# A change to a kernel

A Trainium2 kernel in raw Bass. Each change is traced through the code before it is run; then its result is given, and at the end why.

## The inputs

From the reference program:

~~~python
D_MODEL = 2048
BATCH = 1
SEQ = 256
DEPTH = 1
GRID_W = 64
N_META = 16
EPS = 1e-6
NEG_INF = -1e30
NA_HEADS = 8
NA_HEAD_DIM = 128
NA_WIN_ROWS = 8
NA_WIN_COLS = 16
NA_COL_BLOCK = 16
NA_KEY_COLS = NA_COL_BLOCK + NA_WIN_COLS
MLA_HEADS = 8
MLA_Q_RANK = 512
MLA_KV_RANK = 256
MLA_NOPE_DIM = 128
MLA_ROPE_DIM = 64
MLA_V_DIM = 128
MLA_QK_DIM = MLA_NOPE_DIM + MLA_ROPE_DIM
ROPE_THETA = 10000.0
Q_BLOCK = 128
D_FF = 5632
CONV_W = 3
NA_WIDTH = NA_HEADS * NA_HEAD_DIM
MLA_WIDTH = MLA_HEADS * MLA_V_DIM
D_MIX = NA_WIDTH + MLA_WIDTH
IN_COLS = 3 * NA_WIDTH + MLA_Q_RANK + MLA_KV_RANK + MLA_ROPE_DIM
IN_SPLITS = [NA_WIDTH, 2 * NA_WIDTH, 3 * NA_WIDTH, 3 * NA_WIDTH + MLA_Q_RANK, 3 * NA_WIDTH + MLA_Q_RANK + MLA_KV_RANK]
HEAD_DIM = 128
MOBA_HEADS = 8
MOBA_BLOCK = 256
MOBA_TOPK = 3
MOBA_Q_CHUNK = 32
SB_HEADS = 8
SB_Q_BLOCK = 128
POOL_WINDOWS = (2, 4, 8, 16)
POOL_GROUPS = len(POOL_WINDOWS)
POOL_GROUP = 256
POOL_WIDTH = POOL_GROUP * POOL_GROUPS
N_BRANCH = 3
def setup_inputs(seed=0):
    out = dict(first_inputs(seed))
    for name, value in second_inputs(seed + 1).items():
        if name != "x":
            out[name + "_2"] = value
    return out
def setup_inputs(seed=0):
    import zlib
    import numpy as np
    out = dict(_drawn_inputs(seed))
    spreads = {}
    factors = {'conv_b': 8.0,
     'norm_mix_2': 6.208,
     'norm_ffn_2': 17.829,
     'pool_scale_2': 8.0,
     'norm_final_2': 7.919,
     'rel_bias_2': 4.884}
    for name, (base, spread) in spreads.items():
        noise = np.random.default_rng([zlib.crc32(name.encode()), seed]).standard_normal(out[name].shape)
        drawn = base * np.exp(spread * noise) if base else spread * noise
        out[name] = __import__('jax').numpy.asarray(drawn.astype(out[name].dtype))
    for name, factor in factors.items():
        out[name] = (out[name] * factor).astype(out[name].dtype)
    return out
~~~

## The kernel

This version passes the check below. Parts that the changes do not touch are left out, as marked.

~~~python
from contextlib import ExitStack
import numpy as np
import concourse.bass as bass
from concourse import mybir
F32 = mybir.dt.float32
F32R = mybir.dt.float32r
ACT = mybir.ActivationFunctionType
ALU = mybir.AluOpType
AX_X = mybir.AxisListType.X
P = 128
D = 2048
DB = D // P
# ... lines 13 to 26 left out
FFB = FF // P
# ... lines 28 to 31 left out
NA_WIDE = 216
ROPE = 64
# ... lines 34 to 37 left out
GC = 512
CE = 1024
RING = 4
# ... lines 41 to 44 left out
CF = FFB // 2
# ... lines 46 to 61 left out
def chunks_behind(at, j=0):
    return at.n + j if isinstance(at, At) else at.i * at.chunks + (at.first.n + j)
def groups_behind(at, per, j=0):
# ... lines 65 to 75 left out
def build(nc, hT, wts, vecs, ident, ones, tril, triu, cos_sin, na_bias, moba_bias,
          inv_count, final_row, out):
    NCH = wts.shape[0]
    with ExitStack() as ctx:
        def sb(name, shape, dt=F32):
            return ctx.enter_context(nc.sbuf_tensor(name, shape, dt))
        def sem(name):
            return ctx.enter_context(nc.semaphore(name))
# ... lines 84 to 89 left out
        whi = sb("whi", [P, RING, CE], F32R)
        wlo = sb("wlo", [P, RING, CE], F32R)
# ... lines 92 to 106 left out
        def at(name, offset, shape, dt=F32):
# ... lines 108 to 153 left out
        bias = at("bias", 26112, [P, 3, NA_WIDE])
        bias2 = at("bias2", T0 + 4352, [P, 2, SEQ])
        acts = at("acts", 0, [P, 2, FFB, SEQ], F32R)
        acth, actl = acts[:, 0], acts[:, 1]
# ... lines 158 to 181 left out
        ms = at("ms", T0 - 4 * DB * SEQ, [P, 2, DB, SEQ], F32R)
        mh, ml = ms[:, 0], ms[:, 1]
        def over_x(name, offset, shape):
            return nc.alloc_sbuf_tensor_at(name, shape, F32, offset=x_base + 4 * offset)
        y = over_x("y", 0, [P, 2, D])
        gain_row = over_x("gain_row", 2 * D, [P, D])
        y_sq = over_x("y_sq", 3 * D, [P, 2, GC])
# ... lines 189 to 194 stand in the diff
        kpe_g = quad_b[0:ROPE, 3, :]
        raw_landed = [sem(f"raw_landed{s}") for s in range(RING)]
        hi_ready, lo_ready = sem("hi_ready"), sem("lo_ready")
        chunk_used = sem("chunk_used")
        block_done = sem("block_done")
        bank_free = sem("bank_free")
        group_out = sem("group_out")
        vec_landed, consts_landed, eps_ready = sem("vec_landed"), sem("consts_landed"), sem("eps_ready")
        gains_landed, ones_landed = sem("gains_landed"), sem("ones_landed")
        half_hi_ready = sem("half_hi_ready")
        pair_landed = [sem(f"pair_landed{b}") for b in range(DB // 2)]
        warm_ready = sem("warm_ready")
        cq_scaled = sem("cq_scaled")
        xh_ready = sem("xh_ready")
        sq_ready, sq_used = sem("sq_ready"), sem("sq_used")
        x_ready = sem("x_ready")
        ss_ready, ss_sum, rs_ready = sem("ss_ready"), sem("ss_sum"), sem("rs_ready")
        lat_hi, lat_ready, lat_sum, lat_rs = sem("lat_hi"), sem("lat_ready"), sem("lat_sum"), sem("lat_rs")
        lat_added = sem("lat_added")
        silu_in, silu_out = sem("silu_in"), sem("silu_out")
        act_hi, act_ready, act_turned = sem("act_hi"), sem("act_ready"), sem("act_turned")
        bias_landed, bias_free = sem("bias_landed"), sem("bias_free")
        tables_landed = sem("tables_landed")
        pool_step, pool_ready = sem("pool_step"), sem("pool_ready")
        tri_ready = sem("tri_ready")
        root_sum = sem("root_sum")
        yb_hi, yb_ready = sem("yb_hi"), sem("yb_ready")
# ... lines 222 to 227 stand in the diff
        SB = {s: sem(f"sb_{s}") for s in ("copy", "z", "zs", "ln", "sp", "sh", "sl", "cum", "u", "exp", "a", "pv", "out", "done")}
        class Att:
            def __init__(self, kind, rows, tiles, keys, key_rows, scale, sx, pt, vt, osq, small, ss, windows=None):
                self.sx, self.pt, self.vt, self.osq, self.small, self.ss = sx, pt, vt, osq, small, ss
                self.kind, self.rows, self.tiles, self.keys, self.scale = kind, rows, tiles, keys, scale
                self.nq = rows * tiles
                windows = windows or [(0, (t + 1) * rows if kind == "moba" else keys) for t in range(tiles)]
# ... lines 235 to 262 left out
        AT_IN2 = AT_DOWN.past(4 * CF, 4)
# ... lines 264 to 271 left out
        AT_END = AT_DOWN2.past(4 * CF, 4)
# ... lines 273 to 279 left out
        assert AT_END.n + RING == NCH
# ... lines 281 to 283 left out
            return ap.rearrange("p (r c) -> p c r", r=ROWS)
        def in_columns(ap):
            return ap.rearrange("p (c r) -> p c r", r=ROWS)
        def both_ends(ap):
            return ap.rearrange("p (b m) -> p b m", m=META)[:, ::NA_KEYS // META - 1, :]
        def twice(ap):
            return ap.unsqueeze(1).to_broadcast([P, 2, META])
        def flat(ap):
# ... lines 292 to 297 stand in the diff
            return acc[rows, ob, first:first + n].rearrange("p (a s) -> p s a", s=2)
        def pooled(g, ob):
            return aux[:, 2 * g + ob // 2, ob % 2 * SEQ:(ob % 2 + 1) * SEQ]
        def in_order(ap):
            return ap.rearrange("p (a s) -> p s a", s=2)
        def both_parts(ob):
            return acc[:, ob, 0:2 * SEQ].rearrange("p (k a s) -> p s a k", k=2, s=2)
        def weights_in_turn(ap):
            return ap.rearrange("p (s a) -> p a s", s=2)
# ... lines 307 to 309 left out
        def token_values(t):
            return acc[:, token_bank(t), 0:GC].rearrange("p (e d s) -> p s e d", s=2, e=2)
        def is_rope_keys(at, j):
            return isinstance(at, At) and at.n + j == KPE_CHUNK
        def rope_keys(slot):
            return raw[:, slot, :].rearrange("p (k c) -> p k c", c=ROPE)
        block = ctx.enter_context(nc.Block())
        @block.sync
        def _(sp):
            def load(n, slot):
                sp.dma_start(raw[:, slot, :], wts[bass.ds(n, 1)].rearrange("c p f -> p (c f)"))\
                    .then_inc(raw_landed[slot], 16)
            def load_pair(b):
                sp.dma_start(h[:, 2 * b:2 * b + 2, :], hT[:, 2 * b:2 * b + 2, :]).then_inc(pair_landed[b], 16)
            sp.dma_start(vec[:, 0:DB], vecs[:, 0:DB]).then_inc(gains_landed, 16)
# ... lines 325 to 334 left out
            sp.wait_ge(lo_ready, 1)
# ... lines 336 to 338 left out
            sp.wait_ge(lo_ready, 2)
            load(5, 1)
            sp.wait_ge(lo_ready, 3)
            load(6, 2)
            sp.dma_start(ones_s[:], ones).then_inc(ones_landed, 16)
            sp.wait_ge(lo_ready, 4)
            load(7, 3)
            sp.dma_start(vec[:, DB:NVEC], vecs[:, DB:NVEC]).then_inc(vec_landed, 16)
            for dst, src in ((ident_s[:], ident), (tab[:, 0:2, :], cos_sin)):
                sp.dma_start(dst, src).then_inc(consts_landed, 16)
            with sp.Fori(2, NCH // RING) as i:
# ... lines 350 to 360 stand in the diff
            pool.dma_start(triu_s[:], triu).then_inc(tables_landed, 16)
            pool.dma_start(invc[:], inv_count).then_inc(tables_landed, 16)
            pool.wait_ge(chunk_used, AT_QKV.n)
            pool.sem_inc(bias_free, 1)
            with pool.Fori(0, HEADS) as i:
                pool.wait_ge(bias_free, i + 1)
                pool.dma_start(bias[0:QR], na_bias[bass.ds(i, 1)].rearrange("h q t k -> (h q) t k"))\
                    .then_inc(bias_landed, 16)
            pool.wait_ge(chunk_used, AT_IN2.n + 1)
# ... lines 370 to 383 left out
            for g, w in enumerate(WINDOWS):
                u = qkvu[:, 6 * HEADS + 2 * g:6 * HEADS + 2 * g + 2, :]
                src, step = u, 1
                while step < w:
                    dst = pool_b[:] if step in (2, 8) else pool_a[:]
                    then(pool.tensor_copy(dst[:, :, 0:step], src[:, :, 0:step]))
                    then(pool.tensor_tensor(dst[:, :, step:SEQ], src[:, :, step:SEQ], src[:, :, 0:SEQ - step], ALU.add))
# ... lines 391 to 399 left out
            pool.wait_ge(chunk_used, AT_DOWN2.n)
            pool.dma_start(gain_row[:], final_row).then_inc(row_landed, 16)
        @block.scalar
        def _(act):
            def high_part(at, j):
                j += AHEAD
                act.wait_ge(raw_landed[slot_of(at, j)], loads_of_slot(at, j) * 16)
                if not (isinstance(at, At) and at.n + j < RING):
                    act.wait_ge(chunk_used, chunks_behind(at, j - RING + 1))
                if is_rope_keys(at, j):
                    act.activation(kpe_w[:, :, 0:ROPE], rope_keys(slot_of(at, j)), ACT.Copy).then_inc(hi_ready, 1)
                    return
                act.activation(whi[:, slot_of(at, j), :], raw[:, slot_of(at, j), :], ACT.Copy).then_inc(hi_ready, 1)
# ... lines 413 to 415 left out
            def inv_rms(dst, src, n_features, wait, wait_n, done):
                act.wait_ge(wait, wait_n)
                act.activation(dst, src, ACT.Ln, scale=1.0 / n_features, bias=eps_s[:, 0:1])
                act.drain()
                act.activation(dst, dst, ACT.Exp, scale=-0.5).then_inc(done, 1)
            def residual(at, b0, gain, cols, dst_cols, chunks, evicted, done=2):
# ... lines 422 to 424 left out
                for ob in range(4):
                    act.activation(xh[:, bass.ds(b0 + ob, 1), dst_cols], h[:, bass.ds(b0 + ob, 1), cols],
                                   ACT.Copy, scale=vec[:, bass.ds(b0 + (VEC[gain] + ob), 1)]).then_inc(xh_ready, 1)
                n = cols.stop - cols.start
                act.activation(quad_b[:, :, 0:n], h[:, bass.ds(b0, 4), cols], ACT.Square).then_inc(sq_ready, 1)
            def exponentials(a, hd):
                act.wait_ge(a.s["sx"], hd + 1)
                src = aux if a is MLA else a.sx
                for t in range(a.tiles):
                    n = a.spans[t]
                    last = act.activation(a.sx[0:a.rows, t, 0:n], src[0:a.rows, t, 0:n], ACT.Exp,
                                          bias=a.small[0:a.rows, 0, t:t + 1], scale=1.0,
                                          accum_out=a.small[0:a.rows, 1, t:t + 1])
                last.then_inc(a.s["exp"], 1)
            def copy_transposed(a, hd):
                act.wait_ge(a.s["pt"], hd + 1)
                r = a.kt[0][2]
                if a is not MOBA:
                    act.activation(a.pt[0:r, 0:2, 0:a.nq], aux[0:r, 0:2, 0:a.nq], ACT.Copy).then_inc(a.s["ptc"], 1)
# ... lines 444 to 447 left out
            def copy_values_transposed(a):
                r, r2 = a.kt[0][2], a.kt[2][2]
                if a is NA:
                    act.activation(flat(a.vt), aux[:, 3, 0:3 * P], ACT.Copy).then_inc(a.s["vt"], 1)
                    return
                act.activation(flat(a.vt[0:r, 0:2, :]), aux[0:r, 3, 0:2 * P], ACT.Copy)
                act.activation(a.vt[0:r2, 2, :], aux[0:r2, 3, 2 * P:3 * P], ACT.Copy).then_inc(a.s["vt"], 1)
            def outputs(a, hd, dst, gain):
# ... lines 456 to 462 left out
                act.activation(a.osq[:], aux[:, 3, 0:NQ], ACT.Square).then_inc(a.s["out"], 1)
            def mla_squares(hd):
                if hd == 0:
                    act.wait_ge(bank_free, 4 + 4 * (AT_KVUP.g + 1))
                act.activation(sq2[:, 0, :], flat(qnope[:, bass.ds(hd, 1), :]), ACT.Square)
                act.activation(sq2[:, 1, :], flat(knope[:, bass.ds(hd, 1), :]), ACT.Square).then_inc(MLA.s["sqn"], 1)
                if hd == 0:
                    act.wait_ge(bank_free, 4 + 4 * (AT_KVUP.g + 3))
# ... lines 471 to 481 left out
            def na_squares(hd):
                act.wait_ge(bank_free, 4 + 4 * (AT_QKV.g + 3 * (hd // 4) + 2))
                act.activation(sq2_na[:], qkv[:, 0:2 * HEADS, :].rearrange("p (s e) n -> p s e n", e=HEADS)
                               [:, :, hd, :], ACT.Square).then_inc(NA.s["sq"], 1)
            def na_values(hd):
                act.wait_ge(bank_free, 4 + 4 * (AT_QKV.g + 3 * (hd // 4) + 3))
                v = qkv[:, 2 * HEADS + hd, :]
                act.activation(in_columns(vc_na[:, META:L]), by_column(v[:, META:L]), ACT.Copy)
                act.activation(both_ends(vc_na[:, 0:NA_KEYS]), twice(v[:, 0:META]), ACT.Copy).then_inc(NA.s["vc"], 1)
# ... lines 491 to 501 left out
            def squares_of(q):
                act.activation(squares[:, 4 * q:4 * q + 4, :], h[:, 4 * q:4 * q + 4, :], ACT.Square).then_inc(sq_ready, 1)
# ... lines 504 to 521 left out
            for ob in range(4):
                if ob < 3:
                    act.wait_ge(block_done, ob + 1)
                else:
                    act.wait_ge(chunk_used, CD)
                act.activation(halves(quad_a[:, ob, Q0:L]), bank(ob, NQ), ACT.Copy).then_inc(bank_free, 1)
            high_part(AT_CKV, 0)
            inv_rms(rstd[:], aux[:, 3, 0:L], D, ss_sum, 1, rs_ready)
            def latent(at, k0, blocks, gain, c0):
                act.wait_ge(bank_free, groups_behind(at, 4, 4 + 4))
# ... lines 532 to 660 left out
            for k in range(3):
# ... lines 662 to 673 left out
                act.activation(quad_b[:, :, 0:SEQ], h[:, 4 * k:4 * k + 4, META:L], ACT.Square).then_inc(sq_ready, 1)
# ... lines 675 to 686 left out
            def values_by_token(at, dst):
                act.wait_ge(block_done, groups_behind(at, 3, 1))
                for t in range(2):
                    if t == 1:
                        act.wait_ge(chunk_used, chunks_behind(at, CD))
                    act.activation(dst[:, :, t * P:(t + 1) * P].rearrange("p (s e) d -> p s e d", e=2), token_values(t),
                                   ACT.Copy, scale=roots[:, t:t + 1]).then_inc(bank_free, 2)
# ... lines 694 to 698 left out
            def moba_head(at, i, by_token):
# ... lines 700 to 702 left out
                for j in range(CD):
# ... lines 704 to 708 left out
                    elif j == 5:
                        act.wait_ge(MOBA.s["pv"], i + 1)
                        act.activation(flat(yah[:, bass.ds(i, 1), :]), aux[:, 3, 0:SEQ], ACT.Copy).then_inc(MOBA.s["out"], 1)
# ... lines 712 to 716 left out
            def gates_by_token(at, func=ACT.Sigmoid):
                act.wait_ge(bank_free, groups_behind(at, 4, 4))
                act.wait_ge(block_done, groups_behind(at, 3, 1))
                for t in range(2):
                    if t == 1:
                        act.wait_ge(chunk_used, chunks_behind(at, CD))
                    act.activation(gate_s[:, t, :], acc[:, t, 0:GC], func, scale=roots[:, t:t + 1])\
                        .then_inc(bank_free, 2)
# ... lines 725 to 727 left out
            act.activation(tril_r[:], tril_s[:], ACT.Copy).then_inc(tri_ready, 1)
            with act.Fori(0, 4) as i:
                at = Turn(AT_MERGEA, i, CD + CH, 2)
                for j in range(CD + CH):
# ... lines 732 to 738 left out
                    if step == 0:
                        act.wait_ge(SB["zs"], hd + 1)
                        act.activation(sbl[:], sbz[:], ACT.Abs)
                        act.drain()
                        act.activation(sbl[:], sbl[:], ACT.Exp, scale=-1.0)
                        act.drain()
                        act.activation(sbl[:], sbl[:], ACT.Ln, bias=1.0).then_inc(SB["ln"], 1)
# ... lines 746 to 748 left out
                    elif step == 5:
                        act.wait_ge(SB["pv"], hd + 1)
                        act.activation(flat(ych[:, bass.ds(hd, 1), :]), aux[:, 3, 0:SEQ], ACT.Copy).then_inc(SB["out"], 1)
# ... lines 752 to 754 left out
                    if j in (2, CD):
                        act.wait_ge(SB["sp"], hd + 1)
                        act.activation(sbsh[:], sbs[:], ACT.Copy).then_inc(SB["sh"], 1)
# ... lines 758 to 770 left out
            for g in range(2):
                high_part(AT_MERGEB, g)
                act.wait_ge(chunk_used, AT_POOL.n + g + 1)
                for ob in range(4):
                    k = VEC["pool_scale"] + 4 * g + ob
                    last = act.activation(halves(ybh[:, 4 * g + ob, :]), in_order(pooled(g, ob)), ACT.Copy, scale=vec[:, k:k + 1])
# ... lines 777 to 779 left out
            with act.Fori(0, 3) as i:
# ... lines 781 to 783 left out
                act.activation(mh[:, bass.ds(i * 4, 4), :], turned[:], ACT.Copy).then_inc(m_hi, 1)
# ... lines 785 to 787 left out
            for b in range(2):
                last = act.activation(mh[:, 12 + 2 * b:14 + 2 * b, :].rearrange("p e n -> p (e n)"), aux[:, b, 0:2 * SEQ], ACT.Copy)
# ... lines 790 to 799 left out
            def turned_high(i):
                act.wait_ge(act_turned, i + 1)
                act.activation(acth[:, bass.ds(i * 4, 4), :], turned[:], ACT.Copy).then_inc(act_hi, 1)
# ... lines 803 to 813 left out
            def square_sums(t, k):
                act.wait_ge(bank_free, 4 + 4 * (AT_DOWN2.g + k) + 2 * (t + 1))
                return act.activation(y_sq[:, t, :], y[:, t, k * GC:(k + 1) * GC], ACT.Square, accum_out=sq_sums[:, t, k:k + 1])
            for k in range(4):
                at = AT_DOWN2.past(k * CF, k)
                if k:
                    high_parts(at, 3)
                    for t in range(2):
                        last = square_sums(t, k - 1)
                    last.then_inc(y_squared, 1)
                if k == 0:
# ... lines 825 to 842 stand in the diff
                j += AHEAD
                dve.wait_ge(hi_ready, chunks_behind(at, j + 1))
                if is_rope_keys(at, j):
                    dve.tensor_tensor(kpe_w[:, :, ROPE:2 * ROPE], rope_keys(slot_of(at, j)),
                                      kpe_w[:, :, 0:ROPE].bitcast(F32), ALU.subtract).then_inc(lo_ready, 1)
                    return
                dve.tensor_tensor(wlo[:, slot_of(at, j), :], raw[:, slot_of(at, j), :],
                                  whi[:, slot_of(at, j), :].bitcast(F32), ALU.subtract).then_inc(lo_ready, 1)
# ... lines 851 to 853 left out
            def wait_block(at, chunks, k):
                if k < 3:
                    dve.wait_ge(block_done, groups_behind(at, 3, k + 1))
                else:
                    dve.wait_ge(chunk_used, chunks_behind(at, chunks))
            def times_rms(at, chunks, dst, cols, scale=None, order=range(4)):
                scale = rstd if scale is None else scale
                n = cols.stop - cols.start
                for k, ob in enumerate(order):
                    wait_block(at, chunks, k)
                    dve.tensor_tensor(halves(dst(ob)), bank(ob, n), halves(scale[:, cols]), ALU.mult)\
                        .then_inc(bank_free, 1)
            def sum_parts(at, chunks, dst, ahead=None):
                for ob in range(4):
                    wait_block(at, chunks, ob)
                    dve.tensor_reduce(halves(flat(dst[:, ob:ob + 1, :])), both_parts(ob), AX_X, ALU.add)\
                        .then_inc(bank_free, 1)
                if ahead:
                    low_part(*ahead)
                dve.drain()
# ... lines 874 to 885 left out
            def add_squares(n):
                for half in (2, 1):
                    dve.tensor_tensor(quad_b[:, 0:half, 0:n], quad_b[:, 0:half, 0:n], quad_b[:, half:2 * half, 0:n], ALU.add)
                    dve.drain()
                return dve.tensor_tensor(ss[:, L - n:L], ss[:, L - n:L], quad_b[:, 0, 0:n], ALU.add)
            def residual(at, b0, chunks, gain, cols, dst_cols, xh0, sq0, scale=None, done=2):
                low_parts(at, chunks - (scale is not None), done)
                n = cols.stop - cols.start
                following = shifted(at, chunks, 1)
                if scale is not None:
                    for ob in range(4):
# ... lines 897 to 899 left out
                        dve.tensor_tensor(halves(quad_a[:, ob, 0:n]), bank(ob, n), halves(scale[:, 0:n]), ALU.mult)\
                            .then_inc(bank_free, 1)
                    low_part(following, 0)
                    dve.drain()
# ... lines 904 to 906 left out
                dve.tensor_tensor(hq, hq, quad_a[:, :, 0:n], ALU.add).then_inc(group_out, 1)
# ... lines 908 to 916 left out
            def scaled_scores(a, hd, bias=None, bias_ready=None):
# ... lines 918 to 928 left out
                dve.drain()
# ... lines 930 to 932 left out
            def probabilities(a, hd):
# ... lines 934 to 936 left out
                dve.drain()
# ... lines 938 to 945 left out
            def outputs(a, hd, hi, lo, gain):
# ... lines 947 to 956 left out
                dve.tensor_tensor(a.ss[:, Q0:L], a.ss[:, Q0:L], a.osq[:], ALU.add).then_inc(a.s["done"], 1)
            def rotate(dst, src, step):
                if step != 1:
                    dve.drain()
# ... lines 961 to 974 left out
            def add_query_rope_squares(hd):
                dve.wait_ge(MLA.s["sq"], hd + 1)
                dve.tensor_tensor(sq2[0:ROPE, 0, :], sq2[0:ROPE, 0, :], sqr[:], ALU.add).then_inc(MLA.s["sqa"], 1)
# ... lines 978 to 985 left out
            def mla_rope_normed(hd):
                dve.tensor_tensor(krt[:], kpe, sq2[0:ROPE, 1, :], ALU.mult)
                dve.drain()
# ... lines 989 to 1010 left out
            dve.drain()
            dve.sem_inc(bank_free, 4)
# ... lines 1013 to 1016 left out
            def fold_squares(pair):
# ... lines 1018 to 1020 left out
                dve.drain()
# ... lines 1022 to 1107 left out
            for j in range(6 * CD):
# ... lines 1109 to 1113 left out
                def evict_group():
                    if j % CD == CD - 1:
                        half, part = divmod(j // CD, 3)
                        c0 = 0 if part else Q0
# ... lines 1118 to 1320 left out
            def branch_by_token(gate_at, dst):
                at = shifted(gate_at, CD, 1)
                for t in range(2):
                    if t == 0:
                        dve.wait_ge(block_done, groups_behind(at, 3, 1))
                    else:
                        dve.wait_ge(chunk_used, chunks_behind(at, CH))
                    dve.wait_ge(bank_free, groups_behind(gate_at, 4, 4 + 2 * (t + 1)))
                    dve.tensor_tensor(dst(t), acc[:, 2 + t, 0:GC], gate_s[:, t, :], ALU.mult).then_inc(bank_free, 2)
# ... lines 1330 to 1335 left out
            with dve.Fori(0, 4) as i:
                start = Turn(AT_MERGEA, i, CD + CH, 2)
                for j in range(CD + CH):
# ... lines 1339 to 1346 left out
                    elif step == 1:
                        dve.wait_ge(SB["ln"], hd + 1)
                        dve.scalar_tensor_tensor(sbs[:], sbz[:], 0.0, sbl[:], ALU.max, ALU.add)
                        dve.drain()
                        for c in (0, 2 * P):
                            last = dve.tensor_tensor(sbs[:, c:c + P], sbs[:, c:c + P], triu_s[:], ALU.mult)
                        last.then_inc(SB["sp"], 1)
                        dve.scalar_tensor_tensor(sbz[:], sbz[:], 0.0, sbl[:], ALU.min, ALU.subtract)
                        dve.drain()
# ... lines 1356 to 1367 left out
            def merge_group(at, i, dst):
# ... lines 1369 to 1371 left out
                dve.drain()
# ... lines 1373 to 1391 left out
            with dve.Fori(0, 3) as i:
                at = Turn(AT_MERGEB.past(CD + CH, 2), i, CD + CH, 2)
                dve.drain()
# ... lines 1395 to 1416 left out
            def products_by_token(at):
# ... lines 1418 to 1420 left out
                for t in range(2):
                    if t == 0:
                        dve.wait_ge(block_done, groups_behind(up, 3, 1))
                    else:
                        dve.wait_ge(chunk_used, chunks_behind(up, CD))
                    dve.wait_ge(bank_free, groups_behind(at, 4, 4 + 2 * (t + 1)))
                    dve.scalar_tensor_tensor(gated[:, t, :], acc[:, 2 + t, 0:GC], roots[:, t:t + 1], gate_s[:, t, :],
                                             ALU.mult, ALU.mult).then_inc(bank_free, 2)
                low_part(following, 1)
                dve.drain()
            def turned_parts(at, i):
# ... lines 1432 to 1438 left out
                dve.tensor_tensor(actl[:, bass.ds(i * 4, 4), :], turned[:], acth[:, bass.ds(i * 4, 4), :].bitcast(F32),
# ... lines 1440 to 1451 left out
            def add_product(k, t):
                at = AT_DOWN2.past(k * CF, k)
                if t == 0:
                    dve.wait_ge(block_done, groups_behind(at, 3, 1))
                else:
                    dve.wait_ge(chunk_used, chunks_behind(at, CF))
                yk = halves(y[:, t, k * GC:(k + 1) * GC])
                dve.tensor_tensor(yk, in_order(acc[:, 2 * t + k % 2, 0:GC]), yk, ALU.add).then_inc(bank_free, 2)
            def times_g(k):
                dve.wait_ge(y_squared, k + 1)
                yk = y[:, :, k * GC:(k + 1) * GC]
                return dve.tensor_tensor(yk, yk, gain_row[:, k * GC:(k + 1) * GC].unsqueeze(1).to_broadcast([P, 2, GC]), ALU.mult)
            for k in range(4):
                at = AT_DOWN2.past(k * CF, k)
                for j in range(0 if k else 6, CF if k < 3 else CF - AHEAD):
                    if k or j >= CD:
                        low_part(at, j)
                    if k and j == 0:
                        dve.drain()
                        for t in range(2):
                            add_product(k - 1, t)
                    if k and j == 19:
                        if k == 1:
                            dve.wait_ge(row_landed, 16)
                        last = times_g(k - 1)
                        if k < 3:
                            last.then_inc(y_times_g, 1)
                    first = 3 if k else 6
                    if first <= j < first + 16:
                        turn_h(k, j - first)
# ... lines 1482 to 1494 stand in the diff
                slot = slot_of(at, j)
                pe.wait_ge(lo_ready, chunks_behind(at, j + 1))
                for ob in range(4):
                    if halfway and ob == 2:
                        halfway()
                    if j == 0:
                        pe.wait_ge(bank_free, groups_behind(at, 4, ob + 1))
                    for t in range(2):
                        c = t * GC + ob * P
                        kt = 2 * j + t
                        def low():
                            return pe.matmul(acc[:, ob, 0:SEQ], wlo[:, slot, c:c + P], x_hi(kt), start=False, stop=False)
                        def high(first, final):
                            return pe.matmul(acc[:, ob, 0:2 * SEQ], whi[:, slot, c:c + P], x(kt), start=first, stop=final)
# ... lines 1509 to 1516 left out
                last.then_inc(chunk_used, 1)
            def token_chunk(at, j, chunks, x, pair=None, halfway=None, free=(0, None)):
                slot = slot_of(at, j)
                pe.wait_ge(lo_ready, chunks_behind(at, j + 1))
                for t in range(2):
                    if halfway and t == 1:
                        halfway()
                    if j == 0 and pair is None:
                        pe.wait_ge(bank_free, groups_behind(at, 4, token_bank(t) + 1))
                    elif j == 0 and free[t] is not None:
                        pe.wait_ge(bank_free, groups_behind(at, 4, free[t]))
                    dst = acc[:, token_bank(t) if pair is None else 2 * pair + t, 0:GC]
                    cols = slice(t * P, (t + 1) * P)
                    for k in range(2):
                        kt = 2 * j + k
                        hi, lo = (weights_in_turn(w[:, slot, k * GC:(k + 1) * GC]) for w in (whi, wlo))
                        pe.matmul(dst, x[:, 0, kt, cols], hi, start=kt == 0, stop=False)
                        pe.matmul(dst, x[:, 1, kt, cols], hi, start=False, stop=False)
                        last = pe.matmul(dst, x[:, 0, kt, cols], lo, start=False, stop=kt == 2 * chunks - 1)
                    if j == chunks - 1 and t == 0:
                        last.then_inc(block_done, 3)
                last.then_inc(chunk_used, 1)
            def chunk(at, j, chunks, x_hi, x_lo, n, blocks=4, width=P, row=GC, per_chunk=2, halfway=None, last_order=None):
                slot = slot_of(at, j)
                pe.wait_ge(lo_ready, chunks_behind(at, j + 1))
                for k, ob in enumerate(last_order if last_order and j == chunks - 1 else range(blocks)):
                    if halfway and ob == 2:
                        halfway()
                    if j == 0:
                        pe.wait_ge(bank_free, groups_behind(at, 4, ob + 1))
                    dst = acc[:, ob, 0:n]
                    for t in range(per_chunk):
                        c = t * row + ob * width
                        hi, lo = whi[:, slot, c:c + width], wlo[:, slot, c:c + width]
# ... lines 1551 to 1556 left out
                last.then_inc(chunk_used, 1)
# ... lines 1558 to 1607 left out
            def both(t, first=0):
                cols = slice(first, first + SEQ)
# ... lines 1610 to 1615 left out
            def by_pass(j):
                slot, x_hi, x_lo = j % RING, xtail(xh), xtail(xl)
# ... lines 1618 to 1625 left out
                if j < 2:
                    pe.wait_ge(half_hi_ready, j + 1)
                    if j == 0:
                        pe.wait_ge(bank_free, 4)
# ... lines 1630 to 1633 left out
                if j < CD - 1:
                    one_pass(whi, x_lo, (0, 1))
                    pe.wait_ge(lo_ready, j + 1)
                    one_pass(wlo, x_hi, (0, 1)).then_inc(chunk_used, 1)
# ... lines 1638 to 1642 left out
                last.then_inc(chunk_used, 1)
# ... lines 1644 to 1654 left out
            pe.wait_ge(bank_free, groups_behind(AT_CKV, 4, 4))
# ... lines 1656 to 1662 left out
            last.then_inc(chunk_used, 1)
# ... lines 1664 to 1815 left out
            pe.wait_ge(bank_free, 4 * AT_MERGEA.g + 1)
            with pe.Fori(0, 4) as i:
                start = Turn(AT_MERGEA, i, CD + CH, 2)
                for j in range(CD + CH):
# ... lines 1820 to 1838 left out
                    elif j == 3:
                        cumulate()
                    elif step == 5:
# ... lines 1842 to 1845 left out
            def merge(start, ys, ready):
                with pe.Fori(0, 4) as i:
# ... lines 1848 to 1850 left out
                    pe.wait_ge(*ready)
# ... lines 1852 to 1855 left out
            for g in range(2):
                at = AT_POOL.past(g, 0)
                slot = slot_of(at, 0)
                pe.wait_ge(lo_ready, at.n + 1)
                for ob in range(4):
                    for t in range(2):
                        c = (ob // 2) * 512 + t * 256 + (ob % 2) * P
                        b = 4 * g + 2 * (ob // 2) + t
                        hi, lo = whi[:, slot, c:c + P], wlo[:, slot, c:c + P]
                        pe.matmul(pooled(g, ob), hi, in_turn(ph[:, b, :]), start=t == 0, stop=False)
                        pe.matmul(pooled(g, ob), hi, in_turn(pl[:, b, :]), start=False, stop=False)
                        last = pe.matmul(pooled(g, ob), lo, in_turn(ph[:, b, :]), start=False, stop=t == 1)
                last.then_inc(chunk_used, 1)
# ... lines 1869 to 1885 left out
                token_chunk(AT_FFN2, j, CD, xs, 0, free=(1, 2))
                if j == CD - 2:
                    token_roots()
            for j in range(CD):
                token_chunk(AT_FFN2.past(CD, 1), j, CD, xs, 1)
            with pe.Fori(1, 11) as i:
                at = Turn(AT_FFN2, i, 2 * CD, 2)
                for j in range(CD):
# ... lines 1894 to 1911 stand in the diff
                at = AT_DOWN2.past(k * CF, k)
                together = CF if k < 3 else CF - RING
                for j in range(together):
                    if k == 0 and j in (0, CF - 2):
                        pe.wait_ge(act_ready, 21 + (j > 0))
                    pe.wait_ge(lo_ready, at.n + j + 1)
                    for t in range(2):
# ... lines 1919 to 1928 stand in the diff
    part = w[:, c0:c1]
    if c1 - c0 < width:
        part = np.concatenate([part, np.zeros((w.shape[0], width - (c1 - c0)), w.dtype)], axis=1)
    n = w.shape[0] // (rows * P)
    return part.reshape(n, rows, P, width).transpose(0, 2, 1, 3).reshape(n, P, rows * width)
def _rows_by_column(w):
    m = np.arange(GC)
# ... lines 1936 to 1944 left out
def _layout(inputs):
# ... lines 1946 to 1949 left out
    def groups(w, lo=0, hi=None):
        for c in range(lo, w.shape[1] if hi is None else hi, GC):
# ... lines 1952 to 1964 left out
    for c in range(0, HEADS * P, GC):
        for part in range(3):
            groups(w_in, part * HEADS * P + c, part * HEADS * P + c + GC)
# ... lines 1968 to 1978 left out
    for c in range(0, D, GC):
# ... lines 1980 to 1999 left out
    cols = dict(
# ... lines 2001 to 2028 left out
def _constants():
    f4 = np.float32
    i = np.arange(P)
    half = ROPE // 2
# ... lines 2033 to 2056 left out
~~~

## The check

Each version is built for the chip and then run in the instruction-level simulator with its race detector on. The run must end, and the outputs must be finite and agree with the reference within bounds. A version can fail by a data race, a semaphore race, a deadlock, NaN or inf, wrong values, a read of memory that it has not written, or a refusal by the build. The simulator fills memory that was never written with NaN and refuses most reads of bytes that still belong to an earlier tile.

## Change 1, to the kernel above

~~~diff
--- before.py
+++ after.py
@@ -189,6 +189,8 @@
         sq_sums = over_x("sq_sums", 3 * D + 2 * GC, [P, 2, 4])
         sums_3 = over_x("sums_3", 3 * D + 2 * GC + 8, [P, 2])
         y_root = over_x("y_root", 3 * D + 2 * GC + 16, [P, 2])
+        half_sums = over_x("half_sums", 3 * D + 2 * GC + 24, [P, 2])
+        y_last = over_x("y_last", 3 * D + 2 * GC + 32, [P, GC])
         acc = ctx.enter_context(nc.psum_tensor("acc", [P, 4, 512], F32))
         aux = ctx.enter_context(nc.psum_tensor("aux", [P, 4, 512], F32))
         cos_s, sin_s, kpe, kpe_sq = (tab[:, k, :] for k in range(4))
@@ -222,6 +224,7 @@
         m_sum, m_hi, m_ready = sem("m_sum"), sem("m_hi"), sem("m_ready")
         last_sum, last_turned = sem("last_sum"), sem("last_turned")
         row_landed, y_squared, y_times_g = sem("row_landed"), sem("y_squared"), sem("y_times_g")
+        half_done, half_added, half_squared = sem("half_done"), sem("half_added"), sem("half_squared")
         root_out, out_act, out_dve, stored = sem("root_out"), sem("out_act"), sem("out_dve"), sem("stored")
         STEPS = ("sqn", "sq", "sqa", "vc", "sums", "rs", "qk", "rt", "rh", "rl", "vtp", "vt", "scores", "sx", "exp", "p", "pt", "ptc", "ptd", "pv", "out", "done")
         S = {k: {s: sem(f"{k}_{s}") for s in STEPS} for k in ("na", "mla", "moba")}
@@ -292,6 +295,8 @@
             return ap.rearrange("p e n -> p (e n)")
         def in_turn(ap):
             return ap.rearrange("p (s a) -> p a s", s=2)
+        def half_of(ap, half):
+            return halves(ap)[:, :, half * (GC // 4):(half + 1) * (GC // 4)]
         def halves(ap):
             return ap.rearrange("p (s a) -> p s a", s=2)
         def bank(ob, n, rows=slice(0, P), first=0):
@@ -350,11 +355,16 @@
                 for s in range(RING):
                     sp.wait_ge(lo_ready, i * RING + (s + 1 - RING))
                     load(i * RING + s, s)
-            for t in range(2):
-                for ready, n, k in ((out_act, 1, 0), (out_dve, 1, 3), (out_act, 2, 1), (out_dve, 2, 2)):
-                    sp.wait_ge(ready, 2 * t + n)
-                    sp.dma_start(out[t, :, k * GC:(k + 1) * GC], y[:, t, k * GC:(k + 1) * GC]).then_inc(stored, 16)
-            sp.wait_ge(stored, 8 * 16)
+            def store(t, source, c0, c1, ready, n):
+                sp.wait_ge(ready, n)
+                sp.dma_start(out[t, :, c0:c1], source).then_inc(stored, 16)
+            for ready, n, k in ((out_act, 1, 0), (out_dve, 1, 3), (out_act, 2, 1), (out_dve, 2, 2)):
+                store(0, y[:, 0, k * GC:(k + 1) * GC], k * GC, (k + 1) * GC, ready, n)
+            store(1, y[:, 1, 2 * GC:2 * GC + GC // 2], 2 * GC, 2 * GC + GC // 2, out_dve, 3)
+            store(1, y[:, 1, 0:GC], 0, GC, out_act, 3)
+            store(1, y[:, 1, 2 * GC + GC // 2:3 * GC], 2 * GC + GC // 2, 3 * GC, out_dve, 4)
+            store(1, y_last[:], 3 * GC, 4 * GC, out_dve, 5)
+            sp.wait_ge(stored, 9 * 16)
         @block.gpsimd
         def _(pool):
             pool.wait_ge(lo_ready, CD)
@@ -825,18 +835,31 @@
                     high_parts(at, CD, 2)
                     turned_high(10)
                 high_parts(at, CF if k < 3 else CF - AHEAD, 3 if k else CD)
-            for t in range(2):
-                square_sums(t, 3)
-                if t == 0:
-                    act.wait_ge(y_times_g, 3)
+            def root_of(t, sums):
                 act.drain()
-                act.activation(y_root[:, t:t + 1], sq_sums[:, t, 3:4], ACT.Ln, scale=1.0 / D, bias=sums_3[:, t:t + 1])
+                act.activation(y_root[:, t:t + 1], sums, ACT.Ln, scale=1.0 / D, bias=sums_3[:, t:t + 1])
                 act.drain()
                 act.activation(y_root[:, t:t + 1], y_root[:, t:t + 1], ACT.Exp, scale=-0.5).then_inc(root_out, 1)
                 act.drain()
-                for k in range(2):
-                    yk = y[:, t, k * GC:(k + 1) * GC]
-                    act.activation(yk, yk, ACT.Copy, scale=y_root[:, t:t + 1]).then_inc(out_act, 1)
+            def scaled(t, k):
+                yk = y[:, t, k * GC:(k + 1) * GC]
+                return act.activation(yk, yk, ACT.Copy, scale=y_root[:, t:t + 1]).then_inc(out_act, 1)
+            square_sums(0, 3)
+            act.wait_ge(y_times_g, 3)
+            root_of(0, sq_sums[:, 0, 3:4])
+            scaled(0, 0)
+            scaled(0, 1)
+            for half in range(2):
+                act.wait_ge(half_added, half + 1)
+                last = act.activation(half_of(y_sq[:, 1, :], half), half_of(y[:, 1, 3 * GC:4 * GC], half), ACT.Square,
+                                      accum_out=half_sums[:, half:half + 1])
+                if half == 0:
+                    last.then_inc(half_squared, 1)
+            act.wait_ge(y_times_g, 4)
+            root_of(1, half_sums[:, 1:2])
+            scaled(1, 0)
+            scaled(1, 1)
+            act.dma_start(out[1, :, GC:2 * GC], y[:, 1, GC:2 * GC]).then_inc(stored, 16)
         @block.vector
         def _(dve):
             def low_part(at, j):
@@ -1482,13 +1505,30 @@
             dve.tensor_reduce(sums_3[:], sq_sums[:, :, 0:3], AX_X, ALU.add)
             dve.drain()
             dve.tensor_scalar(sums_3[:], sums_3[:], 1.0 / D, EPS, ALU.mult, ALU.add).then_inc(y_times_g, 1)
-            for t in range(2):
-                add_product(3, t)
-                dve.wait_ge(root_out, t + 1)
-                y3, y2 = y[:, t, 3 * GC:4 * GC], y[:, t, 2 * GC:3 * GC]
-                dve.scalar_tensor_tensor(y3, y3, y_root[:, t:t + 1], gain_row[:, 3 * GC:4 * GC], ALU.mult, ALU.mult)\
-                    .then_inc(out_dve, 1)
-                dve.tensor_scalar(y2, y2, y_root[:, t:t + 1], None, ALU.mult).then_inc(out_dve, 1)
+            add_product(3, 0)
+            dve.wait_ge(root_out, 1)
+            y3, y2 = y[:, 0, 3 * GC:4 * GC], y[:, 0, 2 * GC:3 * GC]
+            dve.scalar_tensor_tensor(y3, y3, y_root[:, 0:1], gain_row[:, 3 * GC:4 * GC], ALU.mult, ALU.mult)\
+                .then_inc(out_dve, 1)
+            dve.tensor_scalar(y2, y2, y_root[:, 0:1], None, ALU.mult).then_inc(out_dve, 1)
+            y3, y2 = y[:, 1, 3 * GC:4 * GC], y[:, 1, 2 * GC:3 * GC]
+            for half in range(2):
+                if half == 0:
+                    dve.wait_ge(half_done, 1)
+                else:
+                    dve.wait_ge(chunk_used, AT_END.n)
+                yh = half_of(y3, 1) if half else halves(y3)
+                dve.tensor_tensor(yh, in_order(acc[:, 2, 0:GC // 2] if half else acc[:, 3, 0:GC]), yh, ALU.add).then_inc(half_added, 1)
+                if half == 0:
+                    dve.wait_ge(half_squared, 1)
+                    dve.scalar_tensor_tensor(sums_3[:, 1:2], half_sums[:, 0:1], 1.0 / D, sums_3[:, 1:2], ALU.mult, ALU.add)\
+                        .then_inc(y_times_g, 1)
+            dve.drain()
+            dve.tensor_tensor(y_last[:], y3, gain_row[:, 3 * GC:4 * GC], ALU.mult)
+            dve.drain()
+            dve.wait_ge(root_out, 2)
+            for part in (y2[:, 0:GC // 2], y2[:, GC // 2:GC], y_last[:]):
+                dve.tensor_scalar(part, part, y_root[:, 1:2], None, ALU.mult).then_inc(out_dve, 1)
         @block.tensor
         def _(pe):
             def wide_chunk(at, j, chunks, x, x_hi, halfway=None):
@@ -1894,18 +1934,22 @@
                     token_chunk(at, j, CD, xs, 0)
                 for j in range(CD):
                     token_chunk(shifted(at, CD, 1), j, CD, xs, 1)
-            def down_tile(at, k, j, t):
+            def down_tile(at, k, j, t, half=None):
                 slot = slot_of(at, j)
-                dst = acc[:, 2 * t + k % 2, 0:GC]
+                a0, a1 = (0, GC // 2) if half is None else (half * (GC // 4), (half + 1) * (GC // 4))
+                dst = acc[:, 2, 0:GC // 2] if half == 1 else acc[:, 2 * t + k % 2, 2 * a0:2 * a1]
                 cols = slice(t * P, (t + 1) * P)
                 for n in range(2):
                     kt = 2 * j + n
-                    hi, lo = (weights_in_turn(w[:, slot, n * GC:(n + 1) * GC]) for w in (whi, wlo))
-                    pe.matmul(dst, acth[:, kt, cols], hi, start=kt == 0, stop=False)
+                    hi, lo = (weights_in_turn(w[:, slot, n * GC:(n + 1) * GC])[:, a0:a1, :] for w in (whi, wlo))
+                    pe.matmul(dst, acth[:, kt, cols], hi, start=kt == (2 * (CF - RING) if half == 1 else 0), stop=False)
                     pe.matmul(dst, actl[:, kt, cols], hi, start=False, stop=False)
                     last = pe.matmul(dst, acth[:, kt, cols], lo, start=False, stop=kt == 2 * CF - 1)
                 if j == CF - 1 and t == 0:
                     last.then_inc(block_done, 3)
+                elif half == 0:
+                    if j == CF - 1:
+                        last.then_inc(half_done, 1)
                 elif t == 1:
                     last.then_inc(chunk_used, 1)
             for k in range(4):
@@ -1919,10 +1963,12 @@
                         if j == 0:
                             pe.wait_ge(bank_free, 4 * at.g + (2 * t if k == 0 else 0))
                         down_tile(at, k, j, t)
-                for t in range(2):
+                for t, half in ((0, None), (1, 0), (1, 1)):
+                    if half == 1 and together < CF:
+                        pe.wait_ge(bank_free, 4 * at.g + 4)
                     for j in range(together, CF):
                         pe.wait_ge(lo_ready, at.n + j + 1)
-                        down_tile(at, k, j, t)
+                        down_tile(at, k, j, t, half)
 def _blocks(a, n):
     return np.ascontiguousarray(np.asarray(a).reshape(n, P).T)
 def _chunks(w, c0, c1, rows=2, width=GC):
~~~

### Trace

1. Hunks in order.
- New over-x buffers `half_sums` and `y_last`.
- New semaphores `half_done`, `half_added`, `half_squared`.
- `half_of` selects 128 of the 256 `a` positions for both `s`.
- The sync queue stores tile 0 as before. Tile 1 goes as four stores from sync, and the final wait is 9*16.
- The scalar tail is split: tile 0 as before, tile 1 with two half squares, `root_of(1, ...)`, two `scaled`, and a new `act.dma_start` of `y[:, 1, GC:2 * GC]`.
- The vector tail has two half additions, a `sums_3` update, `y_last`, and three scalings.
- `down_tile` gains `half`, with `acc[:, 2, 0:256]` as a new destination.
- The PE loop at k = 3 runs (0, None), (1, 0), (1, 1).

2. Space: D = 2048 and GC = 512, so `3 * D + 2 * GC` = 7168. `sq_sums` takes words 7168-7175, `sums_3` 7176-7177, `y_root` 7184-7185, `half_sums` 7192-7193, `y_last` 7200-7711. No two of these overlap. The extent of the region from `x_base` up is in left-out lines; growth is about 2 KiB.

3. Do the PE counts still hold? FFB = 44, so CF = 22. For k < 3, `together` = 22, the second loop is empty and the new wait is skipped. For k = 3, `together` = 18. Chunks 0-17 write bank 1 (t = 0) and bank 3 (t = 1), each raising `chunk_used` on t = 1. Chunks 18-21 with t = 0 finish bank 1, and j = 21 raises `block_done` by 3. Half 0 runs 18-21 into `acc[:, 3, 0:256]` and raises only `half_done`, at j = 21. Half 1 raises `chunk_used` four times. The total is 18 + 4 = 22, so `dve.wait_ge(chunk_used, AT_END.n)` is met exactly at the end. Slots for 18-21 need only chunks 14-17 released, which has already happened.

4. Are the sums complete? Half 0 holds kt 0-43 in bank 3, columns 0-255. Columns 256-511 of bank 3 hold kt 0-35. Bank 2 starts at kt == 36 = 2*(22-4) and holds 36-43 of the second half. The vector engine first adds all 512 columns of bank 3, then bank 2 onto `half_of(y3, 1)`. Nothing is counted twice. Shapes are [P,2,256] against [P,2,256], then [P,2,128] against [P,2,128]. Moving columns of `weights_in_turn(...)[:, a0:a1, :]` run a major, s minor, which `in_order` undoes.

5. Is bank 2 free when half 1 sets `start`? It was last written at k = 2, t = 1, and is read by `add_product(2, 1)`. With the initial 4, that addition brings `bank_free` to 4 + 4*(G+2) + 4 = 4*(G+3) + 4, where G is `AT_DOWN2.g`. That is exactly `pe.wait_ge(bank_free, 4 * at.g + 4)`. The `start` clears written bits in bank 2 only, and bank 3 keeps its bits. The matmuls that write the second half of bank 3 carry no `stop`; the Trainium skill's PSUM page says that `last_mm` has no observable effect on hardware and that hardware allows a synchronised read of a partial sum. The vector read of bank 3 follows `half_done`, and PE then writes only bank 2, so the banks are disjoint.

6. Vector order on tile 1. The first addition raises `half_added` to 1; the scalar engine squares positions 0-127 and raises `half_squared`; the vector engine waits on it. That round trip orders the first write of y3 before the second addition's read. The `sums_3[:, 1:2]` read is ordered after its write because the earlier `root_out` 1 follows `act.wait_ge(y_times_g, 3)`. The update gives three quarter sums/D + EPS + half 0/D, and `y_times_g` becomes 4 (two from `times_g`, one from `sums_3`, one here). `root_of(1, half_sums[:, 1:2])` adds the other half over D. The mean is right, and its opening drain covers `half_sums[:, 1]`.

7. Could `y_last` race with the second square? The square reads y3 and the product writes `y_last`, so both only read y3. `dve.drain()` stands between second addition and product, and another before the scaling. `out_dve` reaches 3, 4, 5 in the order that the stores wait. `out_act` 3 marks `scaled(1, 0)`, matching the store of columns 0-511.

8. Store count: four for tile 0, four from sync for tile 1, one from scalar, nine in all. The wait for 144 can be met only by all of them. Output columns are 1024-1279, 0-511, 1280-1535, 1536-2047 and 512-1023, complete and disjoint.

9. What orders the new scalar-queue DMA? The lines are:
`scaled(1, 1)`
`act.dma_start(out[1, :, GC:2 * GC], y[:, 1, GC:2 * GC]).then_inc(stored, 16)`
`scaled(1, 1)` writes `y[:, 1, 512:1024]` in place and raises `out_act` to 4. No instruction waits for 4: sync waits reach only 3, and the scalar block has no `wait_ge(out_act, ...)` and no `act.drain()` between the two lines. The drains in `root_of` all come before both `scaled` calls.

10. Does the shared queue close that? The Trainium skill's PSUM page separates engine instructions from sequencer instructions: the sequencer waits only for earlier ones to be dispatched, not completed. Its DMA page has the issuing sequencer dispatch the DMA, while the SDMA engines read the bytes and wait on no semaphore. The activation's write of 512 elements per partition and the DMA's read of the same bytes therefore have no ordering edge. Program order on the scalar queue is issue order only. Elsewhere the code treats even two dependent activations as needing a drain, as between `Ln` and `Exp`.

11. Deadlock check: PE half 1 does not need the vector tail beyond `add_product(2, 1)`. Scalar needs `half_added`, and vector needs `half_squared`, in alternating order. Scalar's `square_sums(0, 3)` needs `add_product(3, 0)`, which comes first on the vector queue. Everything advances.

12. Weighing: the arithmetic, bank reuse, counts and cross-engine waits all close. The one open access is the scalar-issued DMA reading `y[:, 1, GC:2 * GC]` straight behind the activation that writes it. The missing edge exists on every schedule, so the race detector is expected to report it before any value comparison. Stale output columns would be the secondary symptom. The remaining doubt is whether the detector takes same-queue DMA issue as ordered. The forecast is a data race.

Verdict before the run: it fails with a data race (chance of passing: 15 in 100).

### Result

The version failed with a data race.

~~~text
RaceCondition: Single-core race (core 0)
READ(y_106) without proper synchronization with prior op WRITE(y_106) which is Activation instruction #1545, but this READ is only synchronized with Activation instructions through #1543. The current op is SDMA packets on HWDGE queue of Activation (qActDynamicHW) engines 0,1,2,3,4,5,6,7,8,9,10,11,12,13,14,15 (#0 on engine 0).
Prior Instruction I-3231 : ACT Activation out=[dt.float32@y_106_set+2560:[[4096, 128], [1, 512]]] in=[dt.float32@y_106_set+2560:[[4096, 128], [1, 512]], 0, dt.float32@y_root_111_set+1:[[2, 128], [1, 1]], 0] func=ActivationFunctionType.Copy  update:S[out_act]++1
Current Instruction I-3232 : ACT DMACopy out=[dt.float32@out_T_set+262656:[[2048, 128], [1, 512]]] in=[dt.float32@y_106_set+2560:[[4096, 128], [1, 512]]] queue=qActDynamicHW mode=Copy oob_is_err=True cce_op=AluOpType.bypass single_packet=False ant_dge_precooked=True  update:S[stored]+=16
~~~

## Trying a fix

Step 9 found this fault. Activation #1545, I-3231, is `scaled(1, 1)`, and I-3232 is the scalar-queue DMA that reads the same 512 words of `y_106`. A repair can hold the issue until `out_act` reaches 4, the increment that I-3231 itself carries.

~~~diff
--- before.py
+++ after.py
@@ -860,4 +860,5 @@
             scaled(1, 0)
             scaled(1, 1)
+            act.wait_ge(out_act, 4)
             act.dma_start(out[1, :, GC:2 * GC], y[:, 1, GC:2 * GC]).then_inc(stored, 16)
         @block.vector
~~~

Four `scaled` calls raise `out_act` by one each, so 4 is reached exactly when `scaled(1, 1)` completes, and the wait needs nothing issued later. The DMA then starts behind its source's write, and `stored` still totals 144. No buffer or count changes. What remains is a fault hidden behind this one; the traced arithmetic makes that unlikely. Chance of passing: 90 in 100.

The patched version passed the check.

The pass confirms that waiting for `out_act` at 4 cures the race, and that neither bank 3's half without a `stop` nor the new buffers fail the check; the patched version was not run on a chip. The order added is no more than the read needs. The DMA stays on the scalar queue, and all that is given up is issuing it before `scaled(1, 1)` completes. No other printed store lacks such a wait.

## Why change 1 failed

The rule that decides the case is on the Trainium skill's PSUM page: an increment attached to an engine instruction fires at its completion, while dispatch is no such signal. The message shows the DMA's read ordered only behind Activation #1543, not behind #1545.

Before the change, the sync queue waited for `out_act` at 2 * 1 + 2 = 4 before it stored these columns.

By the same rule a chip could be harmed: the DMA may store values not yet scaled. Not run on a chip.

The trace in hindsight. The forecast was right, and steps 9 and 10 decided it. Recounted, the 22 chunks, the bank 2 wait of 4*(G+3) + 4, `y_times_g` at 4 and the nine stores (144) hold. The result settles step 12's doubt "whether the detector takes same-queue DMA issue as ordered": it does not. Step 2 left the extent of the `x_base` region open because its lines are left out; the patched version, which keeps the same buffers, passed.

To carry over. When a DMA is issued from the queue of the engine that writes its source, check that something holds its issue until the last write completes, such as a wait for the increment that this write carries; program order on that queue does not hold it.
